# A change to a kernel

A Trainium2 kernel in raw Bass. Each change is traced through the code before it is run; then its result is given, and at the end why.

## The inputs

From the reference program:

~~~python
D_MODEL = 2048
BATCH = 1
SEQ = 256
DEPTH = 2
N_A = DEPTH // 2
N_B = DEPTH - N_A
GLA_HEADS = 4
GLA_DK = D_MODEL // 2 // GLA_HEADS
GLA_DV = D_MODEL // GLA_HEADS
GLA_QK = GLA_HEADS * GLA_DK
GLA_V = GLA_HEADS * GLA_DV
GLA_GATE_RANK = 16
GLA_TAU = 16.0
GLA_CHUNK = 64
MLA_HEADS = 16
MLA_NOPE = 128
MLA_ROPE = 64
MLA_V = 128
MLA_QK = MLA_NOPE + MLA_ROPE
Q_LORA = 512
KV_LORA = 512
ROPE_THETA = 10000.0
Q_BLOCK = 128
D_FF = -(-8 * D_MODEL // (3 * 256)) * 256
EPS = 1e-6
kernel_name = 'yoco_gla_mla_adaln_hybrid'
_drawn_inputs = setup_inputs
def setup_inputs(seed: int = 0) -> dict:
    key = jax.random.key(seed)
    ks = jax.random.split(key, 32)
    f32 = jnp.float32
    D = D_MODEL
    def nrm(k, shape, std):
        return jax.random.normal(k, shape, f32) * std
    def gain(k, shape):
        return 1.0 + 0.02 * jax.random.normal(k, shape, f32)
    offset = jax.random.randint(ks[2], (BATCH, 1), 0, 1024, dtype=jnp.int32)
    positions = offset + jnp.arange(SEQ, dtype=jnp.int32)[None, :]
    return {
        'x': nrm(ks[0], (BATCH, SEQ, D), 1.0),
        'c': nrm(ks[1], (BATCH, D), 1.0),
        'positions': positions,
        'ada_w': nrm(ks[3], (DEPTH, D, 6 * D), 0.5 * D ** -0.5),
        'ada_b': nrm(ks[4], (DEPTH, 6 * D), 0.01),
        'norm_mix': gain(ks[5], (DEPTH, D)),
        'norm_ffn': gain(ks[6], (DEPTH, D)),
        'gla_w_in': nrm(ks[7], (N_A, D, 2 * GLA_QK + 2 * GLA_V + GLA_GATE_RANK), D ** -0.5),
        'gla_w_alpha': nrm(ks[8], (N_A, GLA_GATE_RANK, GLA_QK), GLA_GATE_RANK ** -0.5),
        'gla_b_alpha': nrm(ks[9], (N_A, GLA_QK), 0.01),
        'gla_onorm': gain(ks[10], (N_A, GLA_DV)),
        'gla_w_out': nrm(ks[11], (N_A, GLA_V, D), GLA_V ** -0.5),
        'mla_w_dq': nrm(ks[12], (N_B, D, Q_LORA), D ** -0.5),
        'mla_q_lat_norm': gain(ks[13], (N_B, Q_LORA)),
        'mla_w_uq': nrm(ks[14], (N_B, Q_LORA, MLA_HEADS * MLA_QK), Q_LORA ** -0.5),
        'mla_q_norm': gain(ks[15], (N_B, MLA_QK)),
        'mla_w_out': nrm(ks[16], (N_B, MLA_HEADS * MLA_V, D), (MLA_HEADS * MLA_V) ** -0.5),
        'kv_ada_w': nrm(ks[17], (D, 2 * D), 0.5 * D ** -0.5),
        'kv_ada_b': nrm(ks[18], (2 * D,), 0.01),
        'kv_norm': gain(ks[19], (D,)),
        'kv_w_dkv': nrm(ks[20], (D, KV_LORA + MLA_ROPE), D ** -0.5),
        'kv_lat_norm': gain(ks[21], (KV_LORA,)),
        'kv_w_ukv': nrm(ks[22], (KV_LORA, MLA_HEADS * (MLA_NOPE + MLA_V)), KV_LORA ** -0.5),
        'kv_k_norm': gain(ks[23], (MLA_QK,)),
        'ffn_w_gu': nrm(ks[24], (DEPTH, D, 2 * D_FF), D ** -0.5),
        'ffn_w_down': nrm(ks[25], (DEPTH, D_FF, D), D_FF ** -0.5),
    }
def setup_inputs(seed=0):
    import zlib
    import numpy as np
    out = dict(_drawn_inputs(seed))
    spreads = {}
    factors = {'ada_b': 3.737,
     'norm_mix': 6.863,
     'norm_ffn': 6.602,
     'gla_b_alpha': 8.0,
     'gla_onorm': 8.0,
     'mla_q_lat_norm': 8.0,
     'mla_q_norm': 8.0,
     'kv_ada_b': 8.0,
     'kv_norm': 8.0,
     'kv_lat_norm': 23.96,
     'kv_k_norm': 8.0}
    for name, (base, spread) in spreads.items():
        noise = np.random.default_rng([zlib.crc32(name.encode()), seed]).standard_normal(out[name].shape)
        drawn = base * np.exp(spread * noise) if base else spread * noise
        out[name] = __import__('jax').numpy.asarray(drawn.astype(out[name].dtype))
    for name, factor in factors.items():
        out[name] = (out[name] * factor).astype(out[name].dtype)
    return out
~~~

## The kernel

This version passes the check below. Parts that the changes do not touch are left out, as marked.

~~~python
from contextlib import ExitStack
import numpy as np
import concourse.bass as bass
from concourse import mybir
F32 = mybir.dt.float32
F32R = mybir.dt.float32r
I32 = mybir.dt.int32
ALU = mybir.AluOpType
ACT = mybir.ActivationFunctionType
AX = mybir.AxisListType
P = 128
D = 2048
T = 256
NB = D // P
KQ = NB // 4
# ... lines 16 to 18 left out
RANK = 16
# ... lines 20 to 23 left out
NOPE, ROPE, VD = 128, 64, 128
QKD = NOPE + ROPE
HALF = ROPE // 2
PAIRS = HEADS_B // 2
LORA = 512
LB = LORA // P
# ... lines 30 to 33 left out
GW = 512
# ... lines 35 to 43 left out
T_LOW, T_GLA, T_WOA, T_FFN0 = 0, 1, 49, 65
T_DKV, T_KPE, T_DQ, T_MLA, T_WOB, T_FFN1, T_END = 201, 205, 206, 210, 226, 242, 378
G_LOW, G_GLA, G_WOA, G_FFN0, G_DKV, G_KPE, G_DQ, G_MLA, G_WOB, G_FFN1, G_END = 0, 1, 13, 17, 51, 52, 53, 54, 70, 74, 108
O_N0, O_GLA, O_NF0, O_FFN0, O_NKV, O_NMX, O_LKV, O_LQ, O_MLA, O_NF1, O_FFN1 = 0, 8, 16, 24, 46, 54, 62, 64, 66, 74, 82
E_N0, E_GLA, E_NF0, E_NKV, E_LKV, E_LQ, E_NF1 = 0, 8, 16, 24, 32, 34, 36
# ... lines 49 to 54 stand in the diff
        with eng.Fori(0, m) as i:
            yield i
    else:
# ... lines 58 to 66 left out
def ffn_plan(layer):
# ... lines 68 to 70 left out
    for c, n in enumerate(FFC):
# ... lines 72 to 79 left out
def trunk(nc, x, c, positions, ada_w, ada_b, norm_mix, norm_ffn, gla_w_in, gla_w_alpha, gla_b_alpha, gla_onorm,
          gla_w_out, mla_w_dq, mla_q_lat_norm, mla_w_uq, mla_q_norm, mla_w_out, kv_ada_w, kv_ada_b, kv_norm,
          kv_w_dkv, kv_lat_norm, kv_w_ukv, kv_k_norm, ffn_w_gu, ffn_w_down, out):
    with ExitStack() as ctx:
# ... lines 84 to 87 left out
        def sem(name):
            return ctx.enter_context(nc.semaphore(name))
        raw = sb("raw", [P, 4, 2048])
        whi = sb("whi", [P, 2, 2048], F32R)
        wlo = sb("wlo", [P, 2, 2048], F32R)
        adar = sb("adar", [P, 2, 4, GW])
        acc = sb("acc", [P, GW])
        xt = sb("xt", [P, NB, T])
        hhi = sb("hhi", [P, NB, T], F32R)
        hlo = sb("hlo", [P, NB, T], F32R)
        ahi = sb("ahi", [P, NB, T], F32R)
        alo = sb("alo", [P, NB, T], F32R)
# ... lines 100 to 102 left out
        avec = sb("avec", [P, NB])
        scol = sb("scol", [P, NB])
# ... lines 105 to 107 left out
        alrt = sb("alrt", [RANK, T])
        wah = sb("wah", [RANK, DK])
# ... lines 110 to 114 left out
        kpe = sb("kpe", [P, 2, ROPE])
# ... lines 116 to 121 left out
        def wview(lo, hi, **dims):
            pat = {1: "p (a n) -> p a n", 2: "p (a b n) -> p a b n"}[len(dims)]
            return work[:, lo:hi].rearrange(pat, **dims)
# ... lines 125 to 137 left out
        KOFF = [0, 64, 192, 384]
# ... lines 139 to 164 left out
        pg = ps("pg", [P, 2, 4, T])
        pt = pg[:, :, :, :].rearrange("p s (t b) n -> p s t (b n)", t=2)
        xo = ps("xo", [P, 2, 512])
# ... lines 168 to 174 stand in the diff
        cst_done, dcst_done = sem("cst_done"), sem("dcst_done")
        tr_ready, tr_evac, s_silu = sem("tr_ready"), sem("tr_evac"), sem("s_silu")
        sq_done, ssq_mm, std_done, rstd_done = sem("sq_done"), sem("ssq_mm"), sem("std_done"), sem("rstd_done")
        a_done, n_mul, n_fma, o_hi, o_lo = sem("a_done"), sem("n_mul"), sem("n_fma"), sem("o_hi"), sem("o_lo")
        lr_tr, lr_ready, oa_norm = sem("lr_tr"), sem("lr_ready"), sem("oa_norm")
        la_ready, la_act, la_used, la_dve, kexp, kq_ready = (sem("la_ready"), sem("la_act"), sem("la_used"),
                                                             sem("la_dve"), sem("kexp"), sem("kq_ready"))
        att_ready, att_evac, att_msk, sg_act, oa_ready, og_mul = (sem("att_ready"), sem("att_evac"), sem("att_msk"),
                                                                  sem("sg_act"), sem("oa_ready"), sem("og_mul"))
        f_silu = sem("f_silu")
        rot_c, rot_a, kp_rot, kp_ss = sem("rot_c"), sem("rot_a"), sem("kp_rot"), sem("kp_ss")
        q_rot, bsq, bst, bstd, brs, bqk = sem("q_rot"), sem("bsq"), sem("bst"), sem("bstd"), sem("brs"), sem("bqk")
        tq_ready, tk_ready, te_act, te_dve = sem("tq_ready"), sem("tk_ready"), sem("te_act"), sem("te_dve")
        s_ready, s_mx, s_exp, s_dve = sem("s_ready"), sem("s_mx"), sem("s_exp"), sem("s_dve")
        p_ready, pt_ready, pt_evac, ob_ready, ob_act = (sem("p_ready"), sem("pt_ready"), sem("pt_evac"),
                                                        sem("ob_ready"), sem("ob_act"))
        y_tr, y_ev = sem("y_tr"), sem("y_ev")
# ... lines 192 to 198 left out
        w_ada = {0: rows(ada_w[0]), 1: rows(kv_ada_w), 2: rows(ada_w[1])}
        def ada_src(unit0, rel):
            m, base = (0, MOD0) if unit0 < MODKV else (1, MODKV) if unit0 < MOD1 else (2, MOD1)
# ... lines 202 to 207 stand in the diff
            return v.rearrange("(a n) -> a n", n=P)
        rowsets = [lines(ada_b[0]), lines(kv_ada_b), lines(ada_b[1]), lines(c[0]), lines(norm_mix[0]),
                   lines(norm_mix[1]), lines(norm_ffn[0]), lines(norm_ffn[1]), lines(kv_norm), lines(gla_onorm[0]),
# ... lines 211 to 220 left out
        par_dmas = len(pieces) + 4
        block = ctx.enter_context(nc.Block())
        @block.sync
# ... lines 224 to 230 stand in the diff
                d = tile(raw, s, k, n)
                h = (k + 1) // 2
                return [(d[:, 0:h], w[:, k0:k0 + h, bass.ds(col, n)]),
                        (d[:, h:k], w[:, k0 + h:k0 + k, bass.ds(col, n)])]
            def by_half(s, w, k0, col_a, col_b):
# ... lines 236 to 245 stand in the diff
                        .then_inc(ada_ld[j % 2], 16)
# ... lines 247 to 256 stand in the diff
            a_tile(8, ada_src(8, 0), 3)
            for g in (1, 2):
                for j in range(4):
                    t = 1 + 4 * g + j
                    g_tile(t, t % 4, by_k(t % 4, w_in, 4 * j, 4, GW, 2 * QK_A + (g - 1) * D))
                    a_tile(8 + g, ada_src(8, g), j)
            with sp.Fori(1, HEADS_A) as h:
                for g in range(3):
                    for j in range(4):
# ... lines 266 to 268 left out
                        else:
                            g_tile(t, s, by_k(s, w_in, 4 * j, 4, GW, h * DV + (2 * QK_A + (g - 1) * D)))
                        a_tile(h * 3 + (8 + g), ada_src(8, h * 3 + g), j)
            def square(w, t0, n):
                for i in steps(sp, n):
                    for u in range(2):
                        for j in range(4):
                            s = (t0 + j) % 4
                            g_tile(i * 8 + (t0 + 4 * u + j), s, by_k(s, w, 4 * j, 4, GW, (i * 2 + u) * GW))
            square(w_outa, T_WOA, 2)
            def ffn(layer):
                for kind, t0, g0, o0, n, u0, att, ch, b0 in ffn_plan(layer):
                    for i in steps(sp, n):
                        for u in range(2):
                            for j in range(4):
                                s = (t0 + j) % 4
                                t = i * 8 + (t0 + 4 * u + j)
                                if kind == "up":
                                    col = (i * 2 + u) * 256 + b0 * P
                                    g_tile(t, s, by_half(s, w_gu[layer], 4 * j, col, col + FF))
                                else:
                                    k = FFC[ch] // 2
                                    g_tile(t, s, by_k(s, w_dn[layer], b0 + k * j, k, GW, (i * 2 + u) * GW))
                                if u in att:
                                    rel = i * len(att) + att.index(u)
                                    a_tile(u0 + rel, ada_src(u0, rel), j)
            ffn(0)
            for j in range(4):
                s = (T_DKV + j) % 4
                g_tile(T_DKV + j, s, by_k(s, w_dkv, 4 * j, 4, GW, 0))
            s = T_KPE % 4
            g_tile(T_KPE, s, by_k(s, w_dkv, 0, NB, ROPE, LORA))
            for j in range(4):
                s = (T_DQ + j) % 4
                g_tile(T_DQ + j, s, by_k(s, w_dq, 4 * j, 4, GW, 0))
            def mla_tile(i, k):
                s = (T_MLA + k) % 4
                w, n = ((w_uq, 2 * QKD), (w_ukv, 2 * (NOPE + VD)))[k % 2]
                g_tile(i * 4 + (T_MLA + k), s, by_k(s, w, 0, LB, n, (i * 2 + k // 2) * n))
            for k in range(4):
                mla_tile(0, k)
            for pr, i, u in pairs(sp):
                for m in range(2):
                    if not isinstance(pr, int):
                        mla_tile(i, 4 + 2 * u + m)
                    for j in (2 * m, 2 * m + 1):
                        a_tile(pr + U_MLA, ada_src(U_MLA, pr), j)
            for i in steps(sp, 2):
                for u in range(2):
                    for j in range(4):
                        s = (T_WOB + j) % 4
                        g_tile(i * 8 + (T_WOB + 4 * u + j), s, by_k(s, w_outb, 4 * j, 4, GW, (i * 2 + u) * GW))
                        a_tile(i * 2 + (48 + u), ada_src(48, i * 2 + u), j)
            ffn(1)
            sp.wait_ge(y_ev, 8)
            sp.dma_start(out[0].rearrange("(t p) n -> p t n", p=P), xio).then_inc(out_st, 16)
            sp.wait_ge(out_st, 16)
        @block.gpsimd
        def _(pool):
# ... lines 328 to 340 left out
            def lo_part(o, dst, src, hi):
                pool.wait_ge(o_hi, o + 1)
                pool.tensor_tensor(dst, src, hi.bitcast(F32), ALU.subtract).then_inc(o_lo, 1)
            def norm_lo(o0, n, hi, lo, b0=0):
                for j in range(n):
                    b = b0 + 2 * j
                    lo_part(o0 + j, lo[:, b:b + 2, :], ht[:, j % 2, :].rearrange("p (b n) -> p b n", b=2),
                            hi[:, b:b + 2, :])
# ... lines 349 to 365 left out
            def ffn(layer):
                for kind, t0, g0, o0, n, u0, att, ch, b0 in ffn_plan(layer):
# ... lines 368 to 377 left out
            def rotate(r1, r2, cos, sin, tmp, done, base):
                for k, (a, b) in enumerate(((r1, cos), (r2, sin), (r2, cos), (r1, sin))):
                    ins = pool.tensor_tensor(tmp[k], a, b, ALU.mult)
                ins.then_inc(done, 1)
                pool.wait_ge(done, base + 1)
                pool.tensor_tensor(r1, tmp[0], tmp[1], ALU.subtract)
# ... lines 384 to 386 left out
            rotate(kpe[:, :, 0:HALF], kpe[:, :, HALF:ROPE], COS, SIN, [krt[:, k] for k in range(4)], kp_rot, 0)
            norm_lo(O_LKV, 2, ahi, alo, 0)
            norm_lo(O_LQ, 2, ahi, alo, LB)
            def rotate_q(pr, par):
# ... lines 391 to 395 left out
                rotate(q4[:, :, :, NOPE:NOPE + HALF], q4[:, :, :, NOPE + HALF:QKD], cs[0], cs[1], tmp, q_rot, pr * 2)
# ... lines 397 to 403 left out
                        hhi[:, bass.ds(pr * 2, 2), :])
            norm_lo(O_NF1, 8, hhi, hlo)
# ... lines 406 to 419 stand in the diff
            for v, k, m, r in pieces:
                act.dma_start(vrow[r % P:r % P + m, r // P, :], v[k:k + m, :]).then_inc(par_ld, 16)
            for r, v in ((C_QT, mla_q_norm[0]), (C_KT, kv_k_norm)):
                for h in range(2):
                    act.dma_start(vrow[r % P:r % P + 1, r // P, ROPE * h:ROPE * (h + 1)],
                                  v[NOPE:QKD].rearrange("(a n) -> a n", a=1)).then_inc(par_ld, 16)
            act.wait_ge(tr_evac, 1)
            act.activation(scol[:], cols[:, C_C:C_C + NB], ACT.Silu).then_inc(s_silu, 1)
            def squares(e0, src, n):
                for j in range(n):
                    if e0 + j >= 2:
                        act.wait_ge(ssq_mm, e0 + j - 1)
                    act.activation(sq[:, j % 2, :].rearrange("p (b n) -> p b n", b=2), src[:, 2 * j:2 * j + 2, :],
# ... lines 433 to 436 left out
            def norm_hi(o0, n, dst, b0=0):
                for j in range(n):
                    act.wait_ge(n_fma, FMA[o0] + j + 1)
                    act.activation(dst[:, b0 + 2 * j:b0 + 2 * j + 2, :],
                                   ht[:, j % 2, :].rearrange("p (b n) -> p b n", b=2), ACT.Copy).then_inc(o_hi, 1)
            act.wait_ge(tr_evac, 5)
# ... lines 443 to 449 stand in the diff
                his(T_GLA, 12, h, 1, 1)
                act.wait_ge(la_ready, h + 1)
# ... lines 452 to 461 left out
                his(T_GLA, 12, h, 2, 3)
                act.wait_ge(la_dve, h * 4 + 4)
                for n in range(NCH):
                    for b in range(2):
                        act.activation(a_e[:, b, KOFF[n]:KOFF[n] + CH * (n + 1)], a_c[:, b, 0:CH * (n + 1)], ACT.Exp,
                                       bias=a_cs[:, 0, b, n:n + 1], scale=1.0 / TAU)
                        ins = act.activation(a_qd[:, b, CH * n:CH * (n + 1)], a_c[:, b, CH * n:CH * (n + 1)], ACT.Exp,
# ... lines 469 to 475 stand in the diff
                    act.wait_ge(ssq_mm, h * 2 + (E_GLA + e - 1))
                    act.activation(sq[:, e, :], xo[:, e, :], ACT.Square).then_inc(sq_done, 1)
                std(h * 2 + (E_GLA + 2), DV)
                for e in range(2):
                    act.wait_ge(og_mul, h * 2 + e + 1)
                    act.activation(ahi[:, bass.ds(h * 4 + 2 * e, 2), :],
                                   ht[:, e, :].rearrange("p (b n) -> p b n", b=2), ACT.Copy).then_inc(o_hi, 1)
            def plain(t0, n):
                for i in steps(act, n):
                    his(t0, 8, i, 1, 8)
            def ffn(layer):
                last_down = T_WOA + 16 if layer == 0 else T_WOB + 16
                for kind, t0, g0, o0, n, u0, att, ch, b0 in ffn_plan(layer):
                    if kind == "down":
                        if layer == 1 and ch == 2:
                            for i in steps(act, n, peel=True):
                                his(t0, 8, i, 1, 7 if isinstance(i, int) and i == n - 1 else 8)
                        else:
# ... lines 494 to 504 stand in the diff
                            act.activation(ahi[:, bass.ds(i * 4 + 2 * u, 2), :],
                                           f_a[:, u, :].rearrange("p (b n) -> p b n", b=2), ACT.Copy).then_inc(o_hi, 1)
# ... lines 507 to 516 left out
            his(T_DKV, 4, 0, 1, 4)
            his(T_KPE, 4, 0, 1, 1)
            act.wait_ge(rot_c, 8)
            act.activation(SIN, ang, ACT.Sin).then_inc(rot_a, 1)
# ... lines 521 to 527 stand in the diff
            std(E_LKV + 2, LORA)
            norm_hi(O_LKV, 2, ahi, 0)
            his(T_DQ, 4, 0, 1, 4)
# ... lines 531 to 533 left out
            norm_hi(O_LQ, 2, ahi, LB)
# ... lines 535 to 537 left out
            def square_k(pr, par):
# ... lines 539 to 544 left out
                act.activation(b_st, b_st, ACT.Sqrt, bias=EPSC, scale=1.0 / QKD).then_inc(bstd, 1)
            his(T_MLA, 4, 0, 1, 2)
# ... lines 547 to 549 left out
            his(T_MLA, 4, 0, 3, 1)
            for pr, i, u in pairs(act):
                nxt = not isinstance(pr, int) or pr < PAIRS - 1
                act.wait_ge(tq_ready, pr + 1)
                act.activation(b_qt.rearrange("p h n -> p (h n)"), xo[:, 0, :], ACT.Copy, scale=cols[:, C_QN:C_QN + 1])
                act.wait_ge(tk_ready, pr + 1)
                act.activation(b_kt.rearrange("p h n -> p (h n)"), x3[:], ACT.Copy, scale=cols[:, C_KN:C_KN + 1]) \
                    .then_inc(te_act, 1)
                if not isinstance(pr, int):
                    his(T_MLA + 2 * u, 4, i, 4, 1)
                elif not nxt:
                    his(T_WOB, 4, 0, 0, 1)
                for h in range(2):
                    act.wait_ge(s_mx, pr * 2 + h + 1)
                    for q, (a, b) in enumerate(((0, P), (P, 3 * P))):
# ... lines 565 to 570 left out
                for h in range(2):
                    act.wait_ge(pt_ready, pr * 2 + h + 1)
                    act.activation(b_pt[:, h, :], xo[:, 1 - h, 0:3 * P], ACT.Copy).then_inc(pt_evac, 1)
# ... lines 574 to 577 left out
                act.activation(b_o, x3[:], ACT.Copy).then_inc(ob_act, 1)
                act.wait_ge(ob_act, pr + 1)
                act.activation(hhi[:, bass.ds(pr * 2, 2), :], b_o.rearrange("p (b n) -> p b n", b=2), ACT.Copy) \
                    .then_inc(o_hi, 1)
                if not isinstance(pr, int):
                    his(T_MLA + 2 * u, 4, i, 5, 1)
            plain(T_WOB, 2)
            act.wait_ge(pg_free, G_FFN1)
            squares(E_NF1, xt, 8)
            std(E_NF1 + 8, D)
            norm_hi(O_NF1, 8, hhi)
# ... lines 589 to 609 stand in the diff
                dve.tensor_tensor(mods[:, bass.ds(unit * 4, 4)], x2[:, 508:512], cols[:, bass.ds(unit * 4, 4)],
# ... lines 611 to 617 stand in the diff
            dve.memset(one256[:], 1.0)
            dve.memset(cst[:, 0:1], EPS)
            dve.memset(cst[:, 1:2], 1.0)
# ... lines 621 to 624 left out
            for g in range(4):
                dve.wait_ge(tr_ready, g + 2)
                dve.tensor_copy(xt[:, 4 * g:4 * g + 4, :], pg[:, g % 2]).then_inc(tr_evac, 1)
            def gain(n, unit0, gcol):
                dve.scalar_tensor_tensor(out=avec[:], in0=mods[:, 4 * unit0:4 * unit0 + NB], scalar=1.0,
                                         in1=cols[:, gcol:gcol + NB], op0=ALU.add, op1=ALU.mult).then_inc(a_done, 1)
# ... lines 631 to 635 left out
            def norm_apply(o0, n, src, a, shift):
                for j in range(n):
# ... lines 638 to 641 left out
                    dve.tensor_tensor(v, src[:, 2 * j:2 * j + 2, :], rstd[:, None, :].broadcast_to([P, 2, T]),
                                      ALU.mult).then_inc(n_mul, 1)
                    dve.wait_ge(n_mul, m + 1)
                    for b in range(2):
                        k = 2 * j + b
                        if shift is None:
                            ins = dve.tensor_scalar(v[:, b, :], v[:, b, :], a[:, k:k + 1], None, ALU.mult)
                        else:
                            ins = dve.tensor_scalar(v[:, b, :], v[:, b, :], a[:, k:k + 1], shift[:, k:k + 1],
                                                    ALU.mult, ALU.add)
                    ins.then_inc(n_fma, 1)
# ... lines 653 to 667 stand in the diff
            with dve.Fori(0, HEADS_A) as h:
                unit = h * 3 + 8
                los(T_GLA, 12, h, 1, 1)
                ada(unit, 0)
                dve.wait_ge(la_act, h * 4 + 4)
                dve.tensor_scalar(a_l, a_l, -1.0, 0.0, ALU.mult, ALU.max).then_inc(la_used, 1)
# ... lines 674 to 676 left out
                for b in range(2):
                    dve.tensor_tensor_scan(a_c[:, b, :], one256[:], a_l[:, b, :], 0.0, ALU.mult, ALU.add) \
                        .then_inc(la_dve, 1)
                dve.wait_ge(la_dve, h * 4 + 3)
                for s in range(2):
                    ins = dve.tensor_scalar(a_cs[:, s, :, 1:NCH], a_c[:, :, CH - 1:T - CH:CH],
                                            (-1.0 / TAU, 1.0 / TAU)[s], None, ALU.mult)
                ins.then_inc(la_dve, 1)
# ... lines 685 to 691 stand in the diff
                ada(unit + 1, 0)
                dve.wait_ge(kexp, h + 1)
                dve.wait_ge(pg_free, h * 3 + 2)
                for n in range(NCH):
                    v = a_e[:, :, KOFF[n]:KOFF[n] + CH * (n + 1)]
                    dve.tensor_tensor(v, v, a_qk[:, 2:4, 0:CH * (n + 1)], ALU.mult)
                dve.scalar_tensor_tensor(out=a_qd, in0=a_qk[:, 0:2, :], scalar=float(DK) ** -0.5, in1=a_qd,
                                         op0=ALU.mult, op1=ALU.mult).then_inc(kq_ready, 1)
# ... lines 700 to 706 stand in the diff
                ada(unit + 2, 0)
                dve.wait_ge(att_ready, h + 1)
                dve.tensor_copy(a_att[0:CH, 0, 0:CH], x3[0:CH, 0:CH])
# ... lines 710 to 712 left out
                for j in range(1, 4):
                    los(T_GLA, 12, h, 9 + j, 1)
                    ada(unit + 2, j)
                dve.wait_ge(sg_act, h + 1)
                dve.tensor_tensor(a_sg, a_sg, pg[:, 0], ALU.mult).then_inc(pg_free, 1)
                mod(unit + 2)
# ... lines 719 to 723 left out
                for e in range(2):
                    dve.wait_ge(o_lo, h * 2 + (O_GLA + e - 1))
                    for b in range(2):
                        k = 2 * e + b
                        ins = dve.scalar_tensor_tensor(out=ht[:, e, b * T:(b + 1) * T], in0=xo[:, e, b * T:(b + 1) * T],
                                                       scalar=cols[:, C_ON + k:C_ON + k + 1], in1=rstd[:],
                                                       op0=ALU.mult, op1=ALU.mult)
                    ins.then_inc(oa_norm, 1)
                    dve.wait_ge(oa_norm, h * 2 + e + 1)
                    dve.tensor_tensor(ht[:, e, :], ht[:, e, :],
# ... lines 734 to 740 stand in the diff
                                                   in1=xt[:, bass.ds(blk + b, 1), :].rearrange("p b n -> p (b n)"),
                                                   op0=ALU.mult, op1=ALU.add)
                ins.then_inc(pg_free, 1)
            def down(t0, g0, n, set0, gate_unit, att=(), u0=0, peel=False):
                dve.wait_ge(pg_free, g0)
                dve.wait_ge(mods_done, gate_unit + 4)
                for i in steps(dve, n, peel):
                    for u in range(2):
                        unit = i * len(att) + (u0 + att.index(u)) if u in att else None
                        last = peel and isinstance(i, int) and i == n - 1 and u == 1
                        los(t0 + 4 * u, 8, i, 1, 3 if last else 4, unit)
                        residual(i * 8 + (t0 + 4 * u + 4), None, (set0 + u) % 2, i * 8 + 4 * u,
                                 i * 8 + (4 * gate_unit + 4 * u))
                        if unit is not None:
                            mod(unit)
            def ffn(layer):
                base = MOD0 if layer == 0 else MOD1
                for kind, t0, g0, o0, n, u0, att, ch, b0 in ffn_plan(layer):
                    set0 = g0 % 2
                    if kind == "down":
                        down(t0, g0, n, set0, base + 20, att, u0, peel=(layer == 1 and ch == 2))
                        continue
                    for i in steps(dve, n):
                        for u in range(2):
                            unit = i * len(att) + (u0 + att.index(u)) if u in att else None
                            los(t0 + 4 * u, 8, i, 1, 4, unit)
                            dve.wait_ge(f_silu, i * 2 + (o0 + u + 1 - (O_FFN0, O_FFN1 - FF // T)[layer]))
                            dve.wait_ge(o_lo, i * 2 + (o0 + u - 1))
                            dve.tensor_tensor(f_a[:, u, :].rearrange("p (b n) -> p b n", b=2),
                                              f_s[:, u, :].rearrange("p (b n) -> p b n", b=2),
                                              pg[:, (set0 + u) % 2, 2:4], ALU.mult).then_inc(pg_free, 1)
                            if unit is not None:
                                mod(unit)
# ... lines 774 to 777 left out
            norm_apply(O_NF0, 8, xt, avec, mods[:, 12 * 4:12 * 4 + NB])
# ... lines 779 to 782 left out
            norm_apply(O_NKV, 8, xt, avec, mods[:, 4 * MODKV:4 * MODKV + NB])
            los(T_DKV, 4, 0, 1, 1)
# ... lines 785 to 788 left out
            for t in range(2):
                ins = dve.tensor_scalar(ang[:, t, :], invf[:, 0:HALF], posf[:, t:t + 1], None, ALU.mult)
            ins.then_inc(rot_c, 1)
            dve.wait_ge(rot_c, 2)
            dve.tensor_scalar(angk, ang, float(1.0 / TWO_PI), MAGIC, ALU.mult, ALU.add).then_inc(rot_c, 1)
            dve.wait_ge(rot_c, 3)
            dve.tensor_scalar(angk, angk, MAGIC, None, ALU.subtract).then_inc(rot_c, 1)
            for k, part in enumerate((PI_A, PI_B, PI_C)):
                dve.wait_ge(rot_c, 4 + k)
                dve.scalar_tensor_tensor(out=ang, in0=angk, scalar=-part, in1=ang, op0=ALU.mult, op1=ALU.add) \
                    .then_inc(rot_c, 1)
# ... lines 800 to 809 stand in the diff
            recip(S_LKV)
            norm_apply(O_LKV, 2, latk, cols[:, C_KL:C_KL + LB], None)
            dve.wait_ge(kp_rot, 2)
            dve.tensor_tensor(krw, kpe[:], kpe[:], ALU.mult).then_inc(kp_ss, 1)
# ... lines 814 to 829 stand in the diff
                dve.tensor_reduce(b_st[:, 0:4], b_sq.rearrange("p (a n) -> p a n", a=4), AX.X, ALU.add) \
                    .then_inc(bst, 1)
# ... lines 832 to 838 left out
            def scale_qk(pr, par):
# ... lines 840 to 845 left out
                dve.tensor_tensor(b_qp, q4[:, :, :, NOPE:QKD], r4[:, 0, :, :, None].broadcast_to([P, 2, 2, ROPE]),
                                  ALU.mult)
                q4 = q4[:, :, :, 0:NOPE]
                dve.tensor_tensor(q4, q4, r4[:, 0, :, :, None].broadcast_to([P, 2, 2, NOPE]), ALU.mult) \
                    .then_inc(bqk, 1)
                dve.tensor_tensor(k4, k4, r4[:, 1, :, :, None].broadcast_to([P, 2, 2, NOPE]), ALU.mult)
                dve.tensor_tensor(b_kp, kpe[:, :, None, :].broadcast_to([P, 2, 2, ROPE]),
                                  r4[:, 1, :, :, None].broadcast_to([P, 2, 2, ROPE]), ALU.mult).then_inc(bqk, 1)
            los(T_MLA, 4, 0, 1, 1)
            bring_q(0, 0)
            los(T_MLA, 4, 0, 2, 1)
            ada(U_MLA, 0)
# ... lines 858 to 860 left out
            ada(U_MLA, 1)
            scale_qk(0, 0)
            los(T_MLA, 4, 0, 3, 1)
            for pr, i, u in pairs(dve):
                nxt = not isinstance(pr, int) or pr < PAIRS - 1
                dve.wait_ge(tk_ready, pr + 1)
                dve.tensor_scalar(b_rt[:, 0, :], xo[:, 1, 0:T], cols[:, C_QT:C_QT + 1], None, ALU.mult)
                dve.tensor_scalar(b_rt[:, 1, :], xo[:, 1, T:2 * T], cols[:, C_KT:C_KT + 1], None, ALU.mult) \
                    .then_inc(te_dve, 1)
                ada(pr + U_MLA, 2)
                if nxt:
                    bring_q(pr + 1, (u + 1) % 2)
                ada(pr + U_MLA, 3)
                for h in range(2):
# ... lines 875 to 877 left out
                    dve.scalar_tensor_tensor(out=b_p[:, h, :], in0=s, scalar=float(QKD) ** -0.5,
                                             in1=mask[:].rearrange("p b n -> p (b n)"), op0=ALU.mult,
# ... lines 880 to 885 left out
                    dve.tensor_scalar(b_mx[:, 2 * h:2 * h + 2], b_mx[:, 2 * h:2 * h + 2], -1.0, None, ALU.mult) \
                        .then_inc(s_mx, 1)
                if not isinstance(pr, int):
                    los(T_MLA + 2 * u, 4, i, 4, 1)
                elif not nxt:
                    los(T_WOB, 4, 0, 0, 1)
                for h in range(2):
# ... lines 893 to 895 left out
                    dve.tensor_scalar(b_p[:, h, 0:P], b_p[:, h, 0:P], b_sm[:, 2 * h:2 * h + 1], None, ALU.mult)
                    dve.tensor_scalar(b_p[:, h, P:3 * P], b_p[:, h, P:3 * P], b_sm[:, 2 * h + 1:2 * h + 2], None,
                                      ALU.mult).then_inc(p_ready, 1)
                mod(pr + U_MLA)
                if nxt:
                    sum_q(pr + 1)
                    bring_kv(pr + 1, (u + 1) % 2)
                    ada(pr + (U_MLA + 1), 0)
                    sum_k(pr + 1)
                    ada(pr + (U_MLA + 1), 1)
                    scale_qk(pr + 1, (u + 1) % 2)
                if not isinstance(pr, int):
                    los(T_MLA + 2 * u, 4, i, 5, 1)
            down(T_WOB, G_WOB, 2, 0, MOD1 + 8, (0, 1), 48)
            dve.wait_ge(mods_done, 52)
            gain(4, MOD1 + 16, C_NFFN + NB)
            recip(S_NF1)
            norm_apply(O_NF1, 8, xt, avec, mods[:, 4 * (MOD1 + 12):4 * (MOD1 + 12) + NB])
# ... lines 914 to 918 left out
        def _(pe):
            def split3(dst, w, x_, start, stop):
                (w_h, w_l), (x_h, x_l) = w, x_
                pe.matmul(dst, w_h, x_h, start=start, stop=False, skip_group_check=True)
# ... lines 923 to 948 stand in the diff
                    pe.wait_ge(mods_done, unit)
                if std is not None:
                    pe.wait_ge(std_done, std)
                for b in range(4):
                    ins = pe.matmul(x2[:, 508 + b:509 + b], acc[:, b * P:(b + 1) * P], ones[:, 0:1], start=True, stop=True)
# ... lines 954 to 971 left out
            for g in range(4):
                if g >= 2:
                    pe.wait_ge(tr_evac, g)
                for b in range(4):
                    for tt in range(2):
                        ins = pe.matmul(pg[:, g % 2, b, tt * P:(tt + 1) * P],
                                        xio[:, tt, (4 * g + b) * P:(4 * g + b + 1) * P], ident[:], start=True, stop=True)
# ... lines 979 to 987 left out
            token_tile(0, 0, 1, NB, RANK, 0, h2, True, True)
            pe.wait_ge(pg_free, G_LOW + 1)
            for tt in range(2):
                ins = pe.matmul(x3[0:RANK, tt * P:(tt + 1) * P], a_lr[:, tt, :], ident[:], start=True, stop=True)
            ins.then_inc(lr_tr, 1)
            pe.wait_ge(lr_ready, 1)
            with pe.Fori(0, HEADS_A) as h:
# ... lines 995 to 1001 left out
                for j in range(4):
                    feature_tile(h * 12 + (T_GLA + j), (T_GLA + j) % 2, 0, 4, 4 * j, h2, j, 3)
# ... lines 1004 to 1006 left out
                for j in range(4):
                    token_tile(h * 12 + (T_GLA + 4 + j), (T_GLA + j) % 2, 1, 4, GW, 4 * j, h2, j == 0, j == 3)
                reduce_unit(h * 3 + 9, None)
                pe.wait_ge(kq_ready, h + 1)
                for n in range(NCH):
                    for kt in range((n + 2) // 2):
                        m = min(P, CH * (n + 1) - kt * P)
                        for b in range(2):
                            c0 = KOFF[n] + kt * P
                            ins = pe.matmul(x3[0:m, kt * T + CH * n:kt * T + CH * (n + 1)], a_e[:, b, c0:c0 + m],
# ... lines 1017 to 1019 left out
                for j in range(4):
                    feature_tile(h * 12 + (T_GLA + 8 + j), (T_GLA + j) % 2, 0, 4, 4 * j, h2, j, 3)
# ... lines 1022 to 1037 left out
            def product(t0, g0, n, set0, right, kts=4, o_wait=None, att=(), u0=0, std=None):
                for i in steps(pe, n):
                    for u in range(2):
                        pe.wait_ge(pg_free, i * 2 + (g0 + u - 1))
                        for j in range(4):
                            if u == 0 and o_wait is not None:
                                pe.wait_ge(o_lo, o_wait + ((j + 1) * kts + 1) // 2)
                            feature_tile(i * 8 + (t0 + 4 * u + j), (t0 + j) % 2, (set0 + u) % 2, kts, kts * j, right,
# ... lines 1046 to 1048 left out
            def ffn(layer):
                o_n = O_NF0 if layer == 0 else O_NF1
                for kind, t0, g0, o0, n, u0, att, ch, b0 in ffn_plan(layer):
                    set0 = g0 % 2
                    std = (S_NF0 if layer == 0 else S_NF1) + 1
                    if kind == "up":
                        product(t0, g0, n, set0, h2, 4, o_n, att, u0, std)
# ... lines 1056 to 1159 left out
~~~

## The check

Each version is built for the chip and then run in the instruction-level simulator with its race detector on. The run must end, and the outputs must be finite and agree with the reference within bounds. A version can fail by a data race, a semaphore race, a deadlock, NaN or inf, wrong values, a read of memory that it has not written, or a refusal by the build. The simulator fills memory that was never written with NaN and refuses most reads of bytes that still belong to an earlier tile.

## Change 1, to the kernel above

~~~diff
--- before.py
+++ after.py
@@ -49,6 +49,17 @@
 S_N0, S_GLA, S_NF0, S_NKV, S_LKV, S_LQ, S_NF1 = 0, 1, 5, 6, 7, 8, 9
 FMA = {O_N0: 0, O_NF0: 8, O_NKV: 16, O_NMX: 24, O_LKV: 32, O_LQ: 34, O_NF1: 36}
 U_GLA, U_FFN0, U_MLA, U_WOB, U_FFN1, U_END = 8, 20, 40, 48, 52, 56
+def whole(tiles):
+    return tiles * 2
+def tile_shape(t0, k, per):
+    t = t0 + k
+    if t == T_KPE:
+        return NB, ROPE
+    if T_MLA <= t < T_WOB and t % 2 == T_MLA % 2:
+        return LB, 2 * QKD
+    return 4, GW
+def halves(k):
+    return (0, (k + 1) // 2), ((k + 1) // 2, k)
 def steps(eng, n, peel=False):
     m = n - 1 if peel else n
     if m > 1:
@@ -168,7 +179,7 @@
         x2 = ps("x2", [P, 512])
         x3 = ps("x3", [P, 512])
         raw_ld = [sem(f"raw_ld{i}") for i in range(4)]
-        ada_ld = [sem(f"ada_ld{i}") for i in range(2)]
+        ada_ld = [sem(f"ada_ld{i}") for i in range(4)]
         par_ld, x_ld, pos_ld, wah_ld, out_st = sem("par_ld"), sem("x_ld"), sem("pos_ld"), sem("wah_ld"), sem("out_st")
         hi_done, lo_done, mm_done, pg_free = sem("hi_done"), sem("lo_done"), sem("mm_done"), sem("pg_free")
         ada_used, modp_ready, mods_done = sem("ada_used"), sem("modp_ready"), sem("mods_done")
@@ -202,6 +213,8 @@
             return w_ada[m], (unit0 - base + rel) * GW
         def tile(buf, s, k, n):
             return buf[:, s, 0:k * n].rearrange("p (k n) -> p k n", k=k)
+        def a_slot(j):
+            return adar[:, j] if j < 2 else tile(raw, j, 4, GW)
         def y_bank(g):
             return pt[:, g % 4 // 2, g % 2]
         def lines(v):
@@ -224,7 +237,7 @@
         def _(sp):
             def g_tile(t, s, pieces, first=False):
                 if not first:
-                    sp.wait_ge(lo_done, t - 3)
+                    sp.wait_ge(lo_done, whole(t - 3))
                 for dst, src in pieces:
                     sp.dma_start(dst, src).then_inc(raw_ld[s], 16)
             def by_k(s, w, k0, k, n, col):
@@ -236,10 +249,17 @@
                 d = tile(raw, s, 4, GW)
                 return [(d[:, :, 0:256], w[:, k0:k0 + 4, bass.ds(col_a, 256)]),
                         (d[:, :, 256:512], w[:, k0:k0 + 4, bass.ds(col_b, 256)])]
-            def a_tile(unit, src, j, first=False):
+            def a_tile_start(unit, j):
+                w, col = ada_src(0, unit)
+                if unit:
+                    sp.wait_ge(ada_used, unit * 16 + 4 * j - 12)
+                for h in range(2):
+                    k0 = 4 * j + 2 * h
+                    sp.dma_start(a_slot(j)[:, 2 * h:2 * h + 2, :], w[:, k0:k0 + 2, col:col + GW]) \
+                        .then_inc(ada_ld[j], 16)
+            def a_tile(unit, src, j):
                 w, col = src
-                if not first:
-                    sp.wait_ge(ada_used, (unit * 4 + j - 1) * 4)
+                sp.wait_ge(ada_used, (unit * 4 + j - 1) * 4)
                 for h in range(2):
                     k0 = 4 * j + 2 * h
                     sp.dma_start(adar[:, j % 2, 2 * h:2 * h + 2, :], w[:, k0:k0 + 2, bass.ds(col, GW)]) \
@@ -247,10 +267,12 @@
             sp.dma_start(xio, x[0].rearrange("(t p) n -> p t n", p=P)).then_inc(x_ld, 16)
             for u in range(8):
                 for j in range(4):
-                    a_tile(u, ada_src(0, u), j, first=(u == 0 and j < 2))
+                    a_tile_start(u, j)
                 if u == 0:
                     g_tile(0, 0, by_k(0, w_in, 0, NB, RANK, 2 * QK_A + 2 * D), first=True)
             for n in range(3):
+                if n:
+                    sp.wait_ge(ada_used, 8 * 16 - 8 + 4 * n)
                 g_tile(1 + n, 1 + n, by_half(1 + n, w_in, 4 * n, 0, QK_A), first=True)
                 a_tile(8, ada_src(8, 0), n)
             g_tile(4, 0, by_half(0, w_in, 12, 0, QK_A))
@@ -406,14 +428,16 @@
             ffn(1)
         @block.scalar
         def _(act):
-            def hi(t, s4, s2, n4, free=True, n=2048):
+            def hi(t, s4, s2, n4, free=True, k=4, n=GW):
                 act.wait_ge(raw_ld[s4], n4 * 32 + 32)
-                if free:
-                    act.wait_ge(mm_done, t - 1)
-                act.activation(whi[:, s2, 0:n], raw[:, s4, 0:n], ACT.Copy).then_inc(hi_done, 1)
+                for h, (a, b) in enumerate(halves(k)):
+                    if free:
+                        act.wait_ge(mm_done, whole(t - 2) + (h + 1))
+                    act.activation(whi[:, s2, h * 1024:h * 1024 + (b - a) * n], raw[:, s4, a * n:b * n], ACT.Copy).then_inc(hi_done, 1)
             def his(t0, per, i, first, count):
                 for k in range(first, first + count):
-                    hi(i * per + (t0 + k), (t0 + k) % 4, (t0 + k) % 2, i * (per // 4) + (t0 + k) // 4)
+                    hi(i * per + (t0 + k), (t0 + k) % 4, (t0 + k) % 2, i * (per // 4) + (t0 + k) // 4,
+                       True, *tile_shape(t0, k, per))
             for t in range(2):
                 act.dma_start(posi[:, t:t + 1], positions[0, t * P:(t + 1) * P].rearrange("(p a) -> p a", a=1)) \
                     .then_inc(pos_ld, 16)
@@ -443,7 +467,7 @@
             act.wait_ge(dcst_done, 3)
             squares(E_N0, xt, 8)
             std(E_N0 + 8, D)
-            hi(0, 0, 0, 0, free=False, n=NB * RANK)
+            hi(0, 0, 0, 0, free=False, k=NB, n=RANK)
             norm_hi(O_N0, 8, hhi)
             hi(1, 1, 1, 0, free=False)
             with act.Fori(0, HEADS_A) as h:
@@ -469,7 +493,7 @@
                                              bias=a_cs[:, 1, b, n:n + 1], scale=-1.0 / TAU)
                 ins.then_inc(kexp, 1)
                 his(T_GLA, 12, h, 5, 8)
-                act.wait_ge(mm_done, h * 12 + (T_GLA + 12))
+                act.wait_ge(mm_done, whole(h * 12 + (T_GLA + 12)))
                 act.activation(a_sg, pg[:, 0], ACT.Sigmoid).then_inc(sg_act, 1)
                 act.wait_ge(oa_ready, h + 1)
                 for e in range(2):
@@ -494,11 +518,11 @@
                             plain(t0, n)
                         last_down = t0 + 16
                         continue
-                    act.wait_ge(mm_done, last_down)
+                    act.wait_ge(mm_done, whole(last_down))
                     for i in steps(act, n):
                         for u in range(2):
                             his(t0 + 4 * u, 8, i, 1, 4)
-                            act.wait_ge(mm_done, i * 8 + (t0 + 4 * u + 4))
+                            act.wait_ge(mm_done, whole(i * 8 + (t0 + 4 * u + 4)))
                             act.activation(f_s[:, u, :].rearrange("p (b n) -> p b n", b=2),
                                            pg[:, (g0 + u) % 2, 0:2], ACT.Silu).then_inc(f_silu, 1)
                             act.wait_ge(pg_free, i * 2 + (g0 + u + 1))
@@ -521,7 +545,7 @@
             act.activation(anga, ang, ACT.Abs).then_inc(rot_a, 1)
             act.wait_ge(rot_a, 2)
             act.activation(COS, anga, ACT.Sin, bias=HPIC, scale=-1.0).then_inc(rot_a, 1)
-            act.wait_ge(mm_done, T_DQ)
+            act.wait_ge(mm_done, whole(T_DQ))
             norm_hi(O_NMX, 8, hhi)
             act.wait_ge(pg_free, G_DKV + 1)
             squares(E_LKV, latk, 2)
@@ -589,21 +613,28 @@
             ffn(1)
         @block.vector
         def _(dve):
-            def lo(t, s4, s2, n=2048):
-                dve.wait_ge(hi_done, t + 1)
-                dve.tensor_tensor(wlo[:, s2, 0:n], raw[:, s4, 0:n], whi[:, s2, 0:n].bitcast(F32), ALU.subtract) \
-                    .then_inc(lo_done, 1)
-            def ada(unit, j, n2=None, first=False):
-                dve.wait_ge(ada_ld[j % 2], (unit * 2 + j // 2) * 32 + 32)
+            def lo(t, s4, s2, k=4, n=GW):
+                for h, (a, b) in enumerate(halves(k)):
+                    dve.wait_ge(hi_done, whole(t) + (h + 1))
+                    c0, c1 = h * 1024, h * 1024 + (b - a) * n
+                    dve.tensor_tensor(wlo[:, s2, c0:c1], raw[:, s4, a * n:b * n], whi[:, s2, c0:c1].bitcast(F32),
+                                      ALU.subtract).then_inc(lo_done, 1)
+            def ada(unit, j, start=False, first=False):
+                if start:
+                    buf = a_slot(j)
+                    dve.wait_ge(ada_ld[j], unit * 32 + 32)
+                else:
+                    buf = adar[:, j % 2]
+                    dve.wait_ge(ada_ld[j % 2], (unit * 2 + j // 2 - 8) * 32 + 32)
                 for q in range(4):
                     k = 4 * j + q
                     if k == 0:
                         if not first:
                             dve.wait_ge(modp_ready, unit)
-                        dve.tensor_scalar(acc[:], adar[:, 0, 0, :], scol[:, 0:1], None, ALU.mult).then_inc(ada_used, 1)
+                        dve.tensor_scalar(acc[:], buf[:, 0, :], scol[:, 0:1], None, ALU.mult).then_inc(ada_used, 1)
                     else:
                         dve.wait_ge(ada_used, unit * 16 + k)
-                        dve.scalar_tensor_tensor(out=acc[:], in0=adar[:, j % 2, q, :], scalar=scol[:, k:k + 1],
+                        dve.scalar_tensor_tensor(out=acc[:], in0=buf[:, q, :], scalar=scol[:, k:k + 1],
                                                  in1=acc[:], op0=ALU.mult, op1=ALU.add).then_inc(ada_used, 1)
             def mod(unit):
                 dve.wait_ge(modp_ready, unit + 1)
@@ -611,7 +642,7 @@
                                   ALU.add).then_inc(mods_done, 1)
             def los(t0, per, i, first, count, unit=None):
                 for n, k in enumerate(range(first, first + count)):
-                    lo(i * per + (t0 + k), (t0 + k) % 4, (t0 + k) % 2)
+                    lo(i * per + (t0 + k), (t0 + k) % 4, (t0 + k) % 2, *tile_shape(t0, k, per))
                     if unit is not None:
                         ada(unit, n)
             dve.memset(ones[:], 1.0).then_inc(dcst_done, 1)
@@ -653,15 +684,15 @@
             dve.wait_ge(s_silu, 1)
             for u in range(8):
                 for j in range(4):
-                    ada(u, j, first=(u == 0))
+                    ada(u, j, start=True, first=(u == 0))
                 mod(u)
             dve.wait_ge(mods_done, 8)
             gain(0, 4, C_NMIX)
             recip(S_N0)
-            lo(0, 0, 0, NB * RANK)
+            lo(0, 0, 0, NB, RANK)
             norm_apply(O_N0, 8, xt, avec, mods[:, 0:NB])
             lo(1, 1, 1)
-            dve.wait_ge(mm_done, 1)
+            dve.wait_ge(mm_done, whole(1))
             dve.tensor_copy(a_lr, pt[:, 1, :, 0:RANK]).then_inc(pg_free, 1)
             dve.wait_ge(lr_tr, 1)
             dve.tensor_copy(alrt[:], x3[0:RANK, 0:T]).then_inc(lr_ready, 1)
@@ -685,7 +716,7 @@
                 for j in range(1, 4):
                     los(T_GLA, 12, h, 1 + j, 1)
                     ada(unit, j)
-                dve.wait_ge(mm_done, h * 12 + (T_GLA + 4))
+                dve.wait_ge(mm_done, whole(h * 12 + (T_GLA + 4)))
                 dve.tensor_copy(a_qk, pg[:, 0]).then_inc(pg_free, 1)
                 mod(unit)
                 los(T_GLA, 12, h, 5, 1)
@@ -700,7 +731,7 @@
                 for j in range(1, 4):
                     los(T_GLA, 12, h, 5 + j, 1)
                     ada(unit + 1, j)
-                dve.wait_ge(mm_done, h * 12 + (T_GLA + 8))
+                dve.wait_ge(mm_done, whole(h * 12 + (T_GLA + 8)))
                 dve.tensor_copy(a_v, pt[:, 1]).then_inc(pg_free, 1)
                 mod(unit + 1)
                 los(T_GLA, 12, h, 9, 1)
@@ -734,7 +765,7 @@
                                       a_sg[:, 2 * e:2 * e + 2, :].rearrange("p b n -> p (b n)"), ALU.mult) \
                         .then_inc(og_mul, 1)
             def residual(t, g, set_, blk, gate):
-                dve.wait_ge(mm_done, t)
+                dve.wait_ge(mm_done, whole(t))
                 for b in range(4):
                     ins = dve.scalar_tensor_tensor(out=xt[:, bass.ds(blk + b, 1), :].rearrange("p b n -> p (b n)"),
                                                    in0=pg[:, set_, b, :], scalar=mods[:, bass.ds(gate + b, 1)],
@@ -800,10 +831,10 @@
             dve.wait_ge(rot_c, 7)
             dve.tensor_scalar(ang, ang, 3.1415925, -3.1415925, ALU.min, ALU.max).then_inc(rot_c, 1)
             los(T_DKV, 4, 0, 2, 3)
-            dve.wait_ge(mm_done, T_DKV + 4)
+            dve.wait_ge(mm_done, whole(T_DKV + 4))
             dve.tensor_copy(latk, pg[:, 1]).then_inc(pg_free, 1)
             los(T_KPE, 4, 0, 1, 1)
-            dve.wait_ge(mm_done, T_KPE + 1)
+            dve.wait_ge(mm_done, whole(T_KPE + 1))
             dve.tensor_copy(kpe[:], pt[:, 0, :, 0:ROPE]).then_inc(pg_free, 1)
             gain(3, MOD1 + 4, C_NMIX + NB)
             norm_apply(O_NMX, 8, xt, avec, mods[:, 4 * MOD1:4 * MOD1 + NB])
@@ -814,16 +845,16 @@
             dve.wait_ge(kp_ss, 1)
             dve.tensor_reduce(kss, krw, AX.X, ALU.add).then_inc(kp_ss, 1)
             los(T_DQ, 4, 0, 1, 4)
-            dve.wait_ge(mm_done, T_DQ + 4)
+            dve.wait_ge(mm_done, whole(T_DQ + 4))
             dve.tensor_copy(latq, pg[:, 1]).then_inc(pg_free, 1)
             recip(S_LQ)
             norm_apply(O_LQ, 2, latq, cols[:, C_QL:C_QL + LB], None)
             dve.wait_ge(kp_ss, 2)
             def bring_q(pr, par):
-                dve.wait_ge(mm_done, pr * 2 + (T_MLA + 1))
+                dve.wait_ge(mm_done, whole(pr * 2 + (T_MLA + 1)))
                 dve.tensor_copy(b_q[par], pt[:, 0, :, 0:2 * QKD]).then_inc(pg_free, 1)
             def bring_kv(pr, par):
-                dve.wait_ge(mm_done, pr * 2 + (T_MLA + 2))
+                dve.wait_ge(mm_done, whole(pr * 2 + (T_MLA + 2)))
                 dve.tensor_copy(b_kv[par], pt[:, 1]).then_inc(pg_free, 1)
             def sum_q(pr):
                 dve.wait_ge(bsq, pr * 2 + 1)
@@ -923,26 +954,29 @@
                 pe.matmul(dst, w_h, x_l, start=False, stop=False, skip_group_check=True)
                 return pe.matmul(dst, w_l, x_h, start=False, stop=stop, skip_group_check=True)
             def feature_tile(t, s2, set_, kts, k0, right, j, last_j, dst_cols=4):
-                pe.wait_ge(lo_done, t + 1)
                 r_hi, r_lo = right
-                for k in range(kts):
-                    for b in range(4):
-                        c0 = k * GW + b * P
-                        ins = split3(pg[:, set_, b, :], (whi[:, s2, c0:c0 + P], wlo[:, s2, c0:c0 + P]),
-                                     (r_hi[:, k0 + k, :], r_lo[:, k0 + k, :]),
-                                     start=(j == 0 and k == 0 and b % 2 == 0), stop=(j == last_j and k == kts - 1))
-                ins.then_inc(mm_done, 1)
+                for h, (ka, kb) in enumerate(halves(kts)):
+                    pe.wait_ge(lo_done, whole(t) + (h + 1))
+                    for k in range(ka, kb):
+                        for b in range(4):
+                            c0 = h * 1024 + (k - ka) * GW + b * P
+                            ins = split3(pg[:, set_, b, :], (whi[:, s2, c0:c0 + P], wlo[:, s2, c0:c0 + P]),
+                                         (r_hi[:, k0 + k, :], r_lo[:, k0 + k, :]),
+                                         start=(j == 0 and k == 0 and b % 2 == 0), stop=(j == last_j and k == kts - 1))
+                    ins.then_inc(mm_done, 1)
             def token_tile(t, s2, set_, kts, n, k0, left, first, last):
-                pe.wait_ge(lo_done, t + 1)
                 l_hi, l_lo = left
-                for k in range(kts):
-                    for tt in range(2):
-                        w_h, w_l = whi[:, s2, k * n:(k + 1) * n], wlo[:, s2, k * n:(k + 1) * n]
-                        a_h = l_hi[:, k0 + k, tt * P:(tt + 1) * P]
-                        a_lw = l_lo[:, k0 + k, tt * P:(tt + 1) * P]
-                        ins = split3(pt[:, set_, tt, 0:n], (a_h, a_lw), (w_h, w_l),
-                                     start=(first and k == 0), stop=(last and k == kts - 1))
-                ins.then_inc(mm_done, 1)
+                for h, (ka, kb) in enumerate(halves(kts)):
+                    pe.wait_ge(lo_done, whole(t) + (h + 1))
+                    for k in range(ka, kb):
+                        c0 = h * 1024 + (k - ka) * n
+                        for tt in range(2):
+                            w_h, w_l = whi[:, s2, c0:c0 + n], wlo[:, s2, c0:c0 + n]
+                            a_h = l_hi[:, k0 + k, tt * P:(tt + 1) * P]
+                            a_lw = l_lo[:, k0 + k, tt * P:(tt + 1) * P]
+                            ins = split3(pt[:, set_, tt, 0:n], (a_h, a_lw), (w_h, w_l),
+                                         start=(first and k == 0), stop=(last and k == kts - 1))
+                    ins.then_inc(mm_done, 1)
             def reduce_unit(unit, std):
                 pe.wait_ge(ada_used, unit * 16 + 16)
                 if not isinstance(unit, int) or unit:
~~~

### Trace

1. The diff, hunk by hunk.
 - `whole`, `tile_shape` and `halves` are new helpers.
 - `ada_ld` grows from two to four semaphores.
 - `a_slot(j)` names `adar[:, 0..1]` or raw slots 2 and 3.
 - SP: `g_tile` waits on doubled `lo_done`; `a_tile_start` serves units 0 to 7; raw tiles 2 and 3 gain an `ada_used` wait.
 - ACT: `hi` is two half copies into `whi`, split at column 1024; `mm_done` waits double.
 - DVE: `lo` is two halves, `ada` has a start form, and `mm_done` waits double.
 - PE: `feature_tile` and `token_tile` wait and increment per half.

2. Startup slots. `a_tile_start` waits `ada_used >= unit*16 + 4*j - 12`. The last reader of slot j in unit-1 is op `(unit-1)*16 + 4*j + 4`, the same number. Unit 1: 4, 8, 12, 16. Unit 7, j=3: 112. Unit 0 waits for nothing and fills four different buffers. The numbers are exact.

3. DMA counts. Each unit adds 2x16 to `ada_ld[j]`, and the start form waits `unit*32 + 32`. Could two units be in flight on one semaphore? The Trainium skill's page "DMA: Bandwidth & Descriptors" warns that a shared count can then be filled early. Unit u+1 is issued only after unit u was consumed, and consumption needed the full 32, so each count has one source.

4. Handover to unit 8. After eight units `ada_ld[0]` and `ada_ld[1]` are at 256. The later form gives, for unit 8, j=0: (16+0-8)*32+32 = 288; j=2: 320; unit 9, j=0: 352. `a_tile(8, .., 0)` waits 124, while slot 0's last reader ended at 116. j=1 waits 128 against 120. j=2 waits 132, the end of unit 8's j=0. For the last unit, 55, j=3: (110+1-8)*32+32 = 3328. Units 8 to 55 give slot 1 96 tiles, and 256 + 96*32 = 3328, which agrees.

5. Raw slots 2 and 3 return to weights. `8*16 - 8 + 4*n` is 124 for n=1 and 128 for n=2. Unit 7's j=2 ends at 112+12 = 124 and j=3 at 128. Slot 1 is never an ada slot, so n=0 needs nothing. `raw_ld[2]` and `raw_ld[3]` receive no ada increments, so `hi`'s first threshold of 32 still means the weight tile.

6. Can SP block startup? Its queue is: unit 7, tile 1, ada(8,0) at 124, tile 2 at 124, ada(8,1) at 128, tile 3 at 128, ada(8,2) at 132. DVE finishes unit 7 without any of these. Count 132 needs `los(T_GLA, 12, 0, 1, 1)`, which is tile 2, and then `ada(8,0)`; both transfers are already issued. Tile 4 waits `whole(1)` = 2, both halves of tile 0, which precede that loop. No cycle appears.

7. Early writes to raw. Formerly `g_tile(0,...)` followed `a_tile(0, .., 3)`, which waited `ada_used >= 8`. Now tile 0 and the raw slot 2 and 3 ada loads go out beside the `xio` load. Does `xio`, `vrow` or a setup scratch share raw? Their definitions are in left-out lines. The printed allocation gives raw its own tensor, and `wview` cuts views from `work`; no printed line aliases raw. This stays the unseen part.

8. The half copy on ACT. Half h of tile t waits `2(t-2)+(h+1)`. The former user of `whi[s2]` half h is tile t-2, whose half h makes `mm_done` exactly 2(t-2)+h+1. For t=2 these are 1 and 2; for t=377, 751 and 752. Tiles 0 and 1 go to fresh slots with `free=False`. The region boundary is 1024 for every shape, so different shapes do not cross: 8x16 = 128, 2x512 = 1024, 8x64 = 512, 2x384 = 768.

9. The lo half. It waits `2t + h + 1` on `hi_done`, so that copy is complete, and its own wait for PE covers `wlo`'s previous reader as well. Two fp32-size SBUF inputs with equal widths remain, starting at partition 0. SP's `whole(t - 3)` covers both lo halves of tile t-4, and those follow both hi reads.

10. Shapes against weights. `his(T_DKV, 4, 0, 1, 4)` reaches 205 = `T_KPE`, giving (16, 64). `his(T_DQ, 4, 0, 1, 4)` reaches 210, even, giving (4, 384). In the MLA loop, `T_MLA + 2*u + 4` is even and `+ 5` is odd, matching `w_uq` and `w_ukv`. Tile 226 from `his(T_WOB, 4, 0, 0, 1)` gives (4, 512). Could omitting i misclassify an FFN0 tile? Its static t0+k stays at or below 201, FFN1's starts above 242, and GLA's stays below 14, so neither special case fires.

11. FFN down uses `k = FFC[ch] // 2`, while `tile_shape` says 4. If k is 3, PE's halves are (0,2),(2,3), reading columns 0:1024 and 1024:1536. ACT copied raw 0:1024 and 1024:2048, so the offsets coincide. Columns 1536:2048 are an older tile's written bytes and are unused by PE. Both ACT and PE still emit two increments.

12. PE. The wait `whole(t) + h + 1` matches lo half h. The column is `h*1024 + (k-ka)*n`; at k=3, n=384 that is 1408, where lo's second half put raw 1152. `start` needs k==0, so it occurs only in half 0; for feature tiles b=0 and b=2 clear the two banks once and b=1 and b=3 overwrite cleared bits. Half 1 never restarts, and `stop` falls in the last half. `ins` is set in each half because kts is at least 3. The PSUM page says that matmuls complete in program order, so counts mean completed halves.

13. Totals elsewhere. Every printed wait on `mm_done` is doubled: T_GLA+4, +8 and +12 (the sigmoid), `last_down`, the FFN Silu, residual, DKV, KPE, DQ, `bring_q`, `bring_kv`, the low-rank tile and `hi`'s own. `whole` on loop expressions is the form `(unit * 4 + j - 1) * 4` already used. Left-out lines could hold an undoubled wait; none is printed.

14. Weighing. No printed fault survives. The riskiest new access is the ada tile in raw slots 2 and 3 before weight tiles 2 and 3 land there; the line `sp.wait_ge(ada_used, 8 * 16 - 8 + 4 * n)` closes it. What doubt remains lies in unseen aliases of raw and unseen `mm_done` waits. The forecast is that the check will be met.

Verdict before the run: it passes the check (chance of passing: 84 in 100).

### Result

The version passed the check.

## Why change 1 passed

A near version failed with a data race:

~~~text
RaceCondition: Single-core race (core 0)
WRITE(whi) without proper synchronization with prior op READ(whi) which is PE instruction #137, but this WRITE is only synchronized with PE instructions through #131.
Prior Instruction I-12023 :  PE Matmult out=[dt.float32@pg_set+1536:[[2048, 128], [1, 16]]] in=[dt.float32r@whi_set+128:[[4096, 128], [1, 16]], dt.float32r@hlo_set+2176:[[4096, 128], [1, 128]]] start_tensor_calc=False stop_tensor_calc=False tile_size=(128, 128) tile_position=(0, 0) 
[cut]
~~~

From that version to this one:

~~~diff
--- before.py
+++ after.py
@@ -434,5 +434,5 @@
                     if free:
                         act.wait_ge(mm_done, whole(t - 2) + (h + 1))
-                    act.activation(whi[:, s2, a * n:b * n], raw[:, s4, a * n:b * n], ACT.Copy).then_inc(hi_done, 1)
+                    act.activation(whi[:, s2, h * 1024:h * 1024 + (b - a) * n], raw[:, s4, a * n:b * n], ACT.Copy).then_inc(hi_done, 1)
             def his(t0, per, i, first, count):
                 for k in range(first, first + count):
@@ -617,6 +617,7 @@
                 for h, (a, b) in enumerate(halves(k)):
                     dve.wait_ge(hi_done, whole(t) + (h + 1))
-                    dve.tensor_tensor(wlo[:, s2, a * n:b * n], raw[:, s4, a * n:b * n],
-                                      whi[:, s2, a * n:b * n].bitcast(F32), ALU.subtract).then_inc(lo_done, 1)
+                    c0, c1 = h * 1024, h * 1024 + (b - a) * n
+                    dve.tensor_tensor(wlo[:, s2, c0:c1], raw[:, s4, a * n:b * n], whi[:, s2, c0:c1].bitcast(F32),
+                                      ALU.subtract).then_inc(lo_done, 1)
             def ada(unit, j, start=False, first=False):
                 if start:
@@ -959,5 +960,5 @@
                     for k in range(ka, kb):
                         for b in range(4):
-                            c0 = k * GW + b * P
+                            c0 = h * 1024 + (k - ka) * GW + b * P
                             ins = split3(pg[:, set_, b, :], (whi[:, s2, c0:c0 + P], wlo[:, s2, c0:c0 + P]),
                                          (r_hi[:, k0 + k, :], r_lo[:, k0 + k, :]),
@@ -969,6 +970,7 @@
                     pe.wait_ge(lo_done, whole(t) + (h + 1))
                     for k in range(ka, kb):
+                        c0 = h * 1024 + (k - ka) * n
                         for tt in range(2):
-                            w_h, w_l = whi[:, s2, k * n:(k + 1) * n], wlo[:, s2, k * n:(k + 1) * n]
+                            w_h, w_l = whi[:, s2, c0:c0 + n], wlo[:, s2, c0:c0 + n]
                             a_h = l_hi[:, k0 + k, tt * P:(tt + 1) * P]
                             a_lw = l_lo[:, k0 + k, tt * P:(tt + 1) * P]
~~~

The place most easily broken is the per-half release of `whi` where tile shapes change. ACT rewrites half h of a slot after `act.wait_ge(mm_done, whole(t - 2) + (h + 1))`, which for h=0 proves only that PE finished the first half of tile t-2. So under these waits a first half must stay off the columns that any shape's second half occupies. The code's fixed origin `h * 1024` ensures that: first halves end at 128, 512, 768 or 1024.

The near version started each half at `a * n`. Tile 0 has k=16, n=16, so its second half lay at columns 128:256. Tile 2's first half writes 0:1024 of the same slot after `mm_done` reaches 1, while PE may still be reading 128:256.

The message's matmul reads `whi_set+128`, width 16, with `hlo_set+2176` = 8*256+128: k=8, second token tile, the first k of tile 0's second half. Its output `pg_set+1536` is set 1, second bank, as `token_tile(0, 0, 1, NB, RANK, ...)` gives. The message cuts off before naming the write; tile 2's first half is the likely one.

The deciding rule comes from the code: a half's count may release only bytes that no later half of the same tile still reads. By the same arithmetic, the 64-wide and 384-wide tiles would overlap later 512-wide halves under `a * n`; not run.

On a chip. No chip run of this version is shown, and a pass in the simulator leaves that open.

The trace in hindsight. Step 8 decided it: same-half wait 2(t-2)+h+1, plus a 1024 boundary for every shape, with 8x16 = 128 and 2x384 = 768. Step 12 matched PE's columns (1408 for raw 1152). Step 14 named a different access, ada tiles in raw slots 2 and 3, as riskiest; its closing line is also right.

Recounted: 288, 320, 352 and 3328 hold, as do 124/128 and 751/752.

Steps 10, 11 and 12 leaned on the left-out `FFC` and `ffn_plan` (the 201 limit, k of 3, kts of at least 3). Step 7's aliases of raw and step 13's unseen `mm_done` waits were open; the simulator pass shows no fault from them in the simulated run.

To carry over. When a buffer's release is split into per-part counts and tiles of different shapes share the slot, check that part h covers the same fixed region in every shape, on the writer and all readers, particularly at the first tile after a shape change.
